# A change to a kernel

A Trainium2 kernel in raw Bass. Each change is traced through the code before it is run; then its result is given, and at the end why.

## The inputs

From the reference program:

~~~python
D_MODEL = 1024
BATCH = 1
SEQ = 256
DEPTH = 1
PLE_DIM = 256
D_FF = 2816
FFN_RES_WEIGHT = 0.5
NORM_EPS = 1e-6
Q_BLOCK = 128
MLA_HEADS = 8
MLA_NOPE = 64
MLA_ROPE = 32
MLA_QK = MLA_NOPE + MLA_ROPE
MLA_V = 64
Q_LORA = 384
KV_LORA = 256
ROPE_BASE = 10000.0
SB_HEADS = 8
SB_HEAD_DIM = 64
SB_WIDTH = SB_HEADS * SB_HEAD_DIM
MLA_WIDTH = MLA_HEADS * MLA_V
COL_CQ = Q_LORA
COL_CKV = KV_LORA
COL_KROPE = MLA_ROPE
COL_SB = 3 * SB_WIDTH
COL_GATES = 2 * D_MODEL
IN_COLS = COL_CQ + COL_CKV + COL_KROPE + COL_SB + COL_GATES
SPLITS = list(np.cumsum([COL_CQ, COL_CKV, COL_KROPE, COL_SB])[:])
DEPTH_2 = 2
N_A_LAYERS = DEPTH_2 // 2
N_B_LAYERS = DEPTH_2 - N_A_LAYERS
N_HEADS = 16
HEAD_DIM = 64
N_KV_GROUPS = 4
HEADS_PER_GROUP = N_HEADS // N_KV_GROUPS
D_FF_2 = 4 * D_MODEL
CONV_WIDTH = 3
CMP_BLOCK = 32
CMP_STRIDE = 16
SEL_BLOCK = 64
SEL_TOP_N = 16
WINDOW = 512
PHI_HIDDEN = 256
N_BUCKETS = 32
MAX_DISTANCE = 128
EPS = 1e-6
NEG_INF = -1e30
FORCED_SCORE = 1e9
def setup_inputs(seed=0):
    out = dict(first_inputs(seed))
    for name, value in second_inputs(seed + 1).items():
        if name != "x":
            out[name + "_2"] = value
    return out
def setup_inputs(seed=0):
    import zlib
    import numpy as np
    out = dict(_drawn_inputs(seed))
    spreads = {}
    factors = {'ffn1_norm': 5.319,
     'mix_norm': 4.787,
     'q_latent_norm': 8.0,
     'kv_latent_norm': 8.0,
     'q_head_norm': 8.0,
     'k_head_norm': 8.0,
     'ffn2_norm': 16.116,
     'ple_norm': 200.0,
     'kv_norm_2': 10.466,
     'cmp_pe_k_2': 200.0,
     'cmp_pe_v_2': 155.781,
     'rel_bias_2': 9.742,
     'norm_mix_2': 3.404,
     'norm_mlp_2': 8.0,
     'p': 5.334,
     'w_ple_gate': 7.445,
     'w_ple_proj': 5.198}
    for name, (base, spread) in spreads.items():
        noise = np.random.default_rng([zlib.crc32(name.encode()), seed]).standard_normal(out[name].shape)
        drawn = base * np.exp(spread * noise) if base else spread * noise
        out[name] = __import__('jax').numpy.asarray(drawn.astype(out[name].dtype))
    for name, factor in factors.items():
        out[name] = (out[name] * factor).astype(out[name].dtype)
    return out
~~~

## The kernel

This version passes the check below. Parts that the changes do not touch are left out, as marked.

~~~python
from contextlib import ExitStack
import numpy as np
import concourse.bass as bass
from concourse import mybir
F32 = mybir.dt.float32
F32R = mybir.dt.float32r
BF16 = mybir.dt.bfloat16
I32 = mybir.dt.int32
ALU = mybir.AluOpType
ACT = mybir.ActivationFunctionType
AX = mybir.AxisListType
P = 128
S = 256
D = 1024
KT = D // P
# ... lines 16 to 23 left out
QK = NOPE + ROPE
NCMP = S // 16 - 1
NVALID0 = 7
G_HEADS = 16
# ... lines 28 to 44 left out
PC, _at = {}, 0
for _name, _n in _pieces:
    PC[_name] = _at
# ... lines 48 to 63 left out
ACC, TURN, SUMS = 0, 4, 7
# ... lines 65 to 75 left out
class Steps:
    def __init__(self, eng, sem):
        self.eng, self.sem, self.n = eng, sem, 0
    def inc(self, ins):
        ins.then_inc(self.sem, 1)
        self.n = self.n + 1
    def wait(self):
        self.eng.wait_ge(self.sem, self.n)
    def done(self, ins):
        self.inc(ins)
        self.wait()
def program(nc, x_t, p_t, positions, weights, small, consts, rel_bias, bias_rows, bias_skew, out):
    with ExitStack() as ctx:
        def sb(name, shape, dt=F32):
            return ctx.enter_context(nc.sbuf_tensor(name, shape, dt))
        def sem(name):
            return ctx.enter_context(nc.semaphore(name))
        bank = ctx.enter_context(nc.psum_tensor("bank", [P, 8, 512], F32))
# ... lines 94 to 98 left out
        y_f, y_h, y_l = sb("y_f", [P, KT, S]), sb("y_h", [P, KT, S], F32R), sb("y_l", [P, KT, S], F32R)
# ... lines 100 to 106 left out
        heads = sb("heads", [P, 16, S])
        gate_or_bias = sb("gate_or_bias", [P, 16, S])
        sv = sb("sv", [P, 2, 512])
        mv = sb("mv", [P, 2, 512])
# ... lines 111 to 118 left out
        stat = sb("stat", [P, 64])
        raw_landed = [sem(f"raw_landed{i}") for i in range(RING)]
        hi_split, lo_split, chunk_used = sem("hi_split"), sem("lo_split"), sem("chunk_used")
        x_in, small_in, con_in, relb_in, pos_in, p_in = (
            sem("x_in"), sem("small_in"), sem("con_in"), sem("relb_in"), sem("pos_in"), sem("p_in"))
        setup = sem("setup")
        sq_ready, ss_ready, ms_ready, r0_ready = sem("sq_ready"), sem("ss_ready"), sem("ms_ready"), sem("r0_ready")
        op_hi, op_lo = sem("op_hi"), sem("op_lo")
        ffn_sig, hid_full, hid_hi, hid_lo = sem("ffn_sig"), sem("hid_full"), sem("hid_hi"), sem("hid_lo")
        acc_ready, h_upd, drained = sem("acc_ready"), sem("h_upd"), sem("drained")
        dve_step, act_step = sem("dve_step"), sem("act_step")
        ab_ready, sum_ready, r_ready, rt_mm, conv_full = (
            sem("ab_ready"), sem("sum_ready"), sem("r_ready"), sem("rt_mm"), sem("conv_full"))
        rope_ang, rope_sin = sem("rope_ang"), sem("rope_sin")
        sv_done, qk_raw, ss_head = sem("sv_done"), sem("qk_raw"), sem("ss_head")
        r_head, bc_ready, normed, rot_ready, rope_cos, roped = (
            sem("r_head"), sem("bc_ready"), sem("normed"), sem("rot_ready"), sem("rope_cos"), sem("roped"))
        m_scores, m_max, m_exp, m_prob, m_pt, m_ptc, m_pv = (
            sem("m_scores"), sem("m_max"), sem("m_exp"), sem("m_prob"), sem("m_pt"), sem("m_ptc"), sem("m_pv"))
        s_z, s_abs, s_min, s_ln, s_l, s_e, s_x, s_a, s_pv = (
            sem("s_z"), sem("s_abs"), sem("s_min"), sem("s_ln"), sem("s_l"), sem("s_e"), sem("s_x"), sem("s_a"),
            sem("s_pv"))
        merged_done = sem("merged_done")
        ple_sig = sem("ple_sig")
        bias_ready, bias_out, bias_in = sem("bias_ready"), sem("bias_out"), sem("bias_in")
        bias_mm = sem("bias_mm")
        gates_done, ple_raw, g_raw = sem("gates_done"), sem("ple_raw"), sem("g_raw")
# ... lines 146 to 151 stand in the diff
        y_ready, stored = sem("y_ready"), sem("stored")
        def col(name, i=0, n=1):
            return par[:, SM[name] + i:SM[name] + i + n]
        def cst(name, n, i=0):
            return con[:, CN[name] + i:CN[name] + i + n]
        ident = cst("ident", P)
        flat = lambda t: t[:, :, :].rearrange("p a b -> p (a b)")
        x_flat, sq_flat, y_flat = flat(x_f), flat(sq), flat(y_f)
        x_hf, x_lf = flat(x_h), flat(x_l)
        two = lambda ap: ap.rearrange("p (a b) -> p a b", a=2)
        r_two = r_sb[:, :].rearrange("p (a b) -> p a b", a=1).to_broadcast([P, 2, S])
        hidden = {"ffn1": (y_h[:, 0:4, :], y_l[:, 0:4, :]), "ffn2": (x_h[:, 2:6, :], x_l[:, 2:6, :]),
                  "mlp0": (y_h[:, 0:6, :], y_l[:, 0:6, :]), "mlp1": (y_h[:, 0:6, :], y_l[:, 0:6, :])}
        m_p = [x_flat[:, 384 * i:384 * i + 384] for i in range(2)]
        m_t = [x_flat[:, 768 + 384 * i:1152 + 384 * i] for i in range(2)]
# ... lines 167 to 184 stand in the diff
        def _(sp):
            sp.dma_start(h[:, :, :], x_t).then_inc(x_in, 16)
            sp.dma_start(par[:, :], small).then_inc(small_in, 16)
            for c in range(RING):
                sp.dma_start(raw[:, c, :], weights[c]).then_inc(raw_landed[c], 16)
            sp.dma_start(con[:, :], consts).then_inc(con_in, 16)
            sp.dma_start(relb[0:32, :], rel_bias).then_inc(relb_in, 16)
            sp.dma_start(pos_i[64:96, :], positions.partition_broadcast(32)).then_inc(pos_in, 16)
# ... lines 193 to 201 left out
        def _(pool):
            for n, (t, value) in enumerate(((ones[:, :], 1.0), (zeros[:, :], 0.0), (v_pad[:, :, :], 0.0),
                                            (relb[32:33, :], NEG))):
                if n >= 1:
                    pool.wait_ge(setup, n)
                nc.gpsimd.memset(t, value).then_inc(setup, 1)
            pool.wait_ge(setup, 4)
            for p in range(8):
# ... lines 210 to 213 left out
                y = heads[64:96, 2 * p:2 * p + 2, :]
                cos = rope_tab[64:96, 0:1, :].to_broadcast([32, 2, S])
                nc.gpsimd.tensor_tensor(v_pad[64:96, :, 0:S], y, cos, ALU.mult).then_inc(rope_cos, 1)
            pool.wait_ge(roped, 8)
            nc.gpsimd.memset(v_pad[:, :, 0:2], 0.0).then_inc(setup, 1)
# ... lines 219 to 221 left out
            pool.dma_start(bass.AP(tensor=bias_skew, offset=0, ap=[[P * SKEW, G_HEADS], [SKEW, P], [1, LINE]]),
                           bass.AP(tensor=bias_rows, offset=0, ap=[[LINE, G_HEADS], [0, P], [1, LINE]])
                           ).then_inc(bias_out, 16)
            pool.wait_ge(bias_out, 32)
            pool.wait_ge(m_pv, 2 * HEADS)
            pool.dma_start(heads[:, 0:2, :], p_t).then_inc(p_in, 16)
            pool.wait_ge(merged_done, UPDATES)
            toeplitz = bass.AP(tensor=bias_skew, offset=P - 1, ap=[[LINE, P], [P * SKEW, G_HEADS], [1, S]])
# ... lines 230 to 235 stand in the diff
            def split(c, s, turn):
                act.wait_ge(raw_landed[s], 16 * turn)
                nc.scalar.activation(w_hi[:, s, :], raw[:, s, :], ACT.Copy).then_inc(hi_split, 1)
            def nxt(c):
                if c + RING < N_CHUNKS:
                    act.wait_ge(chunk_used, c + 1)
                    split(c + RING, c % RING, (c + RING) // RING + 1)
            def nxt_in(c0, j, i, step):
# ... lines 244 to 249 left out
            def hi(dst, src, full_sem=None, full_value=None, free=None):
                if full_sem is not None:
                    act.wait_ge(full_sem, full_value)
                if free is not None:
                    act.wait_ge(chunk_used, free)
                nc.scalar.activation(dst, src, ACT.Copy).then_inc(op_hi, 1)
            def gained_hi(dst, src, name, a, b):
                for t in range(a, b):
                    ins = nc.scalar.activation(dst[:, t - a, :], src[:, t - a, :], ACT.Copy, scale=col(name, t))
                ins.then_inc(op_hi, 1)
            def rsqrt(name, rows=slice(0, P)):
                nc.scalar.preload_act_table_set("natural_log_exp_and_others")
                act.wait_ge(ms_ready, NO[name] + 1)
                st.done(nc.scalar.activation(t_a[rows, :], t_m[rows, :], ACT.Ln))
                nc.scalar.activation(t_exp[rows, :], t_a[rows, :], ACT.Exp, scale=-0.5).then_inc(r0_ready, 1)
            def operand(name, dst, free=None, chunks=()):
                for j in range(4):
# ... lines 267 to 273 left out
                    gained_hi(dst[:, 2 * j:2 * j + 2, :], h[:, 2 * j:2 * j + 2, :], name, 2 * j, 2 * j + 2)
# ... lines 275 to 282 left out
            def norm(name, dst, free=None, chunks=(), last_chunk=None):
                operand(name, dst, free, chunks)
# ... lines 285 to 288 left out
            def ffn(name):
                c0, b = C[name], HID[name]
                hid_h = hidden[name][0]
                def hid(slot, f, value, used=None):
# ... lines 293 to 295 left out
                    nc.scalar.activation(hid_h[:, slot + f, :], hid_f[:, f, :], ACT.Copy).then_inc(hid_hi, 1)
# ... lines 297 to 314 left out
            def mlp(name):
                c0, b = C[name], HID[name]
                hid_h = hidden[name][0]
                def hid(slot, value, used=None):
# ... lines 319 to 321 left out
                    nc.scalar.activation(hid_h[:, 2 * slot:2 * slot + 2, :], hid_f[:, :, :],
                                         ACT.Copy).then_inc(hid_hi, 1)
# ... lines 324 to 366 left out
            for p in range(8):
                dst = sq if p < 4 else x_f
# ... lines 369 to 375 left out
            def m_front(hd):
                act.wait_ge(m_max, hd + 1)
                for q in range(2):
                    c = slice(0, 128) if q == 0 else slice(128, 384)
                    o = 4 * (hd % 2) + q
                    nc.scalar.activation(m_p[hd % 2][:, c], m_p[hd % 2][:, c], ACT.Exp, scale=float(QK) ** -0.5,
                                         bias=stat[:, 8 + o:9 + o], accum_out=stat[:, 16 + o:17 + o]).then_inc(m_exp, 1)
            for hd in range(HEADS + 1):
                if hd < HEADS:
# ... lines 385 to 390 left out
                    nc.scalar.activation(s_t2, s_t1, ACT.Ln, bias=1.0).then_inc(s_ln, 1)
                    m_front(hd)
                if hd >= 1:
                    act.wait_ge(s_x, hd)
                    nc.scalar.activation(s_p[(hd - 1) % 2], s_p[(hd - 1) % 2], ACT.Exp).then_inc(s_a, 1)
# ... lines 396 to 405 left out
            for j in range(4):
                if j == 2:
                    nxt(C["branch"])
                    nxt(C["branch"] + 1)
                hi(x_h[:, 2 * j:2 * j + 2, :], x_f[:, 2 * j:2 * j + 2, :], merged_done, j + 1)
            nxt(C["branch"] + 2)
            nxt(C["branch"] + 3)
            w = C["w_out"]
            norm("ffn2", y_h, C["branch"] + 4, (w, w + 1, w + 2), w + 3)
            hi(x_h[:, 0:2, :], heads[:, 0:2, :], p_in, 16)
            ffn("ffn2")
            norm("ple", y_h, C["ple_proj"] - 1, (), C["ple_proj"] - 1)
# ... lines 418 to 430 left out
            with act.Fori(0, 4) as i:
# ... lines 432 to 435 left out
                nc.scalar.activation(y_h[:, bass.ds(i * 2, 2), :], y_f[:, bass.ds(i * 2, 2), :], ACT.Copy).then_inc(op_hi, 1)
# ... lines 437 to 443 left out
            for j in range(4):
                gained_hi(y_h[:, 2 * j:2 * j + 2, :], h[:, 2 * j:2 * j + 2, :], "mix1", 2 * j, 2 * j + 2)
            for j in range(1, 6):
                nxt(c + j)
            hi(x_hf[:, 0:960], y_flat[:, 0:960], blk_ready, 4, C["nsa_q"])
            hi(x_hf[:, 960:1920], y_flat[:, 960:1920], blk_ready, 8)
# ... lines 450 to 452 left out
            nc.scalar.activation(nsa_g[:, :, :], nsa_g[:, :, :], ACT.Sigmoid).then_inc(g_sig, 1)
            nxt(C["nsa_gate"])
            for j in range(4):
                if j % 2 == 1:
                    act.wait_ge(chunk_used, C["phi"] + j + 1)
                    nc.scalar.activation(t_exp[:, 0:120], bank[:, SUMS, 0:120], ACT.Sigmoid).then_inc(phi_sig, 1)
                    act.wait_ge(phi_hid, j // 2 + 1)
# ... lines 460 to 482 stand in the diff
            squares("final")
            rsqrt("final")
        @block.vector
        def _(dve):
            st = Steps(dve, dve_step)
            V = nc.vector
            def split(s, count):
                dve.wait_ge(hi_split, count)
                V.tensor_tensor(w_lo[:, s, :], raw[:, s, :], w_hi[:, s, :].bitcast(F32), ALU.subtract).then_inc(lo_split, 1)
# ... lines 492 to 500 left out
            def lo(dst, src, hi_part):
                made[0] += 1
                dve.wait_ge(op_hi, made[0])
                V.tensor_tensor(dst, src, hi_part.bitcast(F32), ALU.subtract).then_inc(op_lo, 1)
            def rsqrt(name, ss, rows=slice(0, P), width=D, r_out=None, last=None):
                dve.wait_ge(ss_ready, NO[name] + 1)
                V.tensor_scalar(t_m[rows, :], ss, 1.0 / width, EPS, ALU.mult, ALU.add).then_inc(ms_ready, 1)
                dve.wait_ge(r0_ready, NO[name] + 1)
                st.done(V.tensor_tensor(t_a[rows, :], t_exp[rows, :], t_exp[rows, :], ALU.mult))
                st.done(V.scalar_tensor_tensor(out=t_a[rows, :], in0=t_a[rows, :], scalar=-0.5, in1=t_m[rows, :],
                                               op0=ALU.mult, op1=ALU.mult))
                ins = V.scalar_tensor_tensor(out=r_out, in0=t_a[rows, :], scalar=1.5, in1=t_exp[rows, :],
                                             op0=ALU.add, op1=ALU.mult)
                if last is None:
                    st.done(ins)
                else:
                    ins.then_inc(last, 1)
            def gained_lo(dst, src, hi_part, name, a, b):
                made[0] += 1
                dve.wait_ge(op_hi, made[0])
                for t in range(a, b):
                    ins = V.scalar_tensor_tensor(out=dst[:, t - a, :], in0=src[:, t - a, :], scalar=col(name, t),
                                                 in1=hi_part[:, t - a, :].bitcast(F32), op0=ALU.mult,
                                                 op1=ALU.subtract)
                ins.then_inc(op_lo, 1)
            def operand_piece(name, d_h, d_l, j):
                assert made[0] == PC[name] + j
                a = slice(2 * j, 2 * j + 2)
                gained_lo(d_l[:, a, :], h[:, a, :], d_h[:, a, :], name, 2 * j, 2 * j + 2)
            def sum_tiles(name):
                dve.wait_ge(sq_ready, SQ[name] + 2)
                st.done(V.tensor_tensor(sq[:, 0:2, :], sq[:, 0:2, :], sq[:, 2:4, :], ALU.add))
# ... lines 533 to 536 left out
                V.tensor_tensor(sq[:, 0, :], sq[:, 0, :], sq[:, 1, :], ALU.add).then_inc(sum_ready, 1)
            def update_piece(scale, j):
                hj = h[:, 2 * j:2 * j + 2, :]
                V.scalar_tensor_tensor(out=hj, in0=two(bank[:, ACC + j, :]), scalar=scale, in1=hj, op0=ALU.mult,
                                       op1=ALU.add).then_inc(h_upd, 1)
# ... lines 542 to 566 left out
            def ffn(name):
                c0, b = C[name], HID[name]
                hid_h, hid_l = hidden[name]
                def swiglu(f, count, used):
                    dve.wait_ge(chunk_used, used)
                    V.tensor_tensor(t_ab[:, :, :], two(bank[:, TURN + f, :]), r_two, ALU.mult).then_inc(ab_ready, 1)
# ... lines 573 to 576 left out
                def hid(slot, f, count):
                    dve.wait_ge(hid_hi, count)
                    V.tensor_tensor(hid_l[:, slot + f, :], hid_f[:, f, :], hid_h[:, slot + f, :].bitcast(F32),
                                    ALU.subtract).then_inc(hid_lo, 1)
# ... lines 581 to 598 left out
            def mlp(name):
# ... lines 600 to 607 left out
                def hid(slot, count):
                    dve.wait_ge(hid_hi, count)
                    V.tensor_tensor(hid_l[:, 2 * slot:2 * slot + 2, :], hid_f[:, :, :],
                                    hid_h[:, 2 * slot:2 * slot + 2, :].bitcast(F32), ALU.subtract).then_inc(hid_lo, 1)
# ... lines 612 to 681 left out
            V.tensor_tensor(sq[:, 0, :], sq[:, 0, :], sq[:, 2, :], ALU.add).then_inc(sum_ready, 1)
            dve.wait_ge(sq_ready, SQ["c_kv"] + 1)
            V.tensor_tensor(sq[:, 3, :], sq[:, 3, :], sq[:, 4, :], ALU.add).then_inc(sum_ready, 1)
# ... lines 685 to 710 left out
            V.tensor_copy(heads[64:96, 8:16, :], k_rope[0:ROPE, :].rearrange("p (a b) -> p a b", a=1).to_broadcast([ROPE, 8, S])).then_inc(qk_raw, 1)
            for t in range(2):
                b = two(bank[:, 4 + t, :])
                for e in range(2):
                    k = heads[0:NOPE, 8 + 4 * t + e:8 + 4 * t + e + 3:2, :]
                    rows = slice(64 * e, 64 * e + 64)
                    V.tensor_tensor(k, b[rows], lat_two[1][rows], ALU.mult).then_inc(qk_raw, 1)
            for t in range(2):
                V.tensor_scalar(mv[:, t, :], bank[:, 6 + t, :], r_tok[:, 1, t:t + 1], None, ALU.mult).then_inc(qk_raw, 1)
# ... lines 720 to 729 left out
            def rope(p):
# ... lines 731 to 738 left out
                V.tensor_tensor(y, hid_f[64:96, :, :], v_pad[64:96, :, 0:S], ALU.add).then_inc(roped, 1)
# ... lines 740 to 750 left out
            for hd in range(HEADS + 1):
                o = 4 * (hd % 2)
                if hd < HEADS:
# ... lines 754 to 765 left out
                    st.wait()
                    V.tensor_scalar(stat[:, 8 + o:10 + o], stat[:, o:o + 2], -float(QK) ** -0.5, None,
                                    ALU.mult).then_inc(m_max, 1)
                if hd >= 1:
# ... lines 770 to 772 left out
                    V.tensor_tensor(s_p[(hd - 1) % 2], bank[:, 3, 0:384], cst("sb_neg", 384), ALU.add).then_inc(s_x, 1)
# ... lines 774 to 777 left out
                if hd < HEADS:
# ... lines 779 to 786 left out
                    V.tensor_tensor(lm, lm, s_m.rearrange("p (a b) -> p a b", a=3)[:, 0:3:2, :],
                                    ALU.subtract).then_inc(s_l, 1)
# ... lines 789 to 798 left out
            for half in range(2):
                for t in range(2):
                    m = 4 * half + t
                    j = 2 * half + t
                    dve.wait_ge(chunk_used, C["branch"] + 2 * half + 1)
# ... lines 804 to 807 left out
                    dve.wait_ge(chunk_used, C["branch"] + 2 * half + 2)
                    st.done(V.tensor_tensor(sq[:, 0:2, :], two(bank[:, m + 2, :]), gate[:, 8 + 2 * j:10 + 2 * j, :], ALU.mult))
                    V.tensor_tensor(x_f[:, 2 * j:2 * j + 2, :], hid_f[:, :, :], sq[:, 0:2, :],
                                    ALU.add).then_inc(merged_done, 1)
# ... lines 812 to 823 left out
            for j in range(4):
                y, hj = y_f[:, 2 * j:2 * j + 2, :], h[:, 2 * j:2 * j + 2, :]
                dve.wait_ge(chunk_used, c + j + 1)
                V.tensor_tensor(y, two(bank[:, ACC + j, :]), r_two, ALU.mult).then_inc(ple_raw, 1)
# ... lines 828 to 831 left out
                V.tensor_tensor(hj, hj, y, ALU.add).then_inc(h_upd, 1)
# ... lines 833 to 839 left out
            dve.wait_ge(setup, 5)
            with dve.Fori(0, 4) as i:
                c0 = C["conv_in"]
                st.n = i * 8 + n
                for j in range(2):
                    dve.wait_ge(chunk_used, i * 3 + (c0 + j + 1))
                    V.tensor_tensor(t_ab[:, :, :], two(bank[:, TURN + j, :]), r_two, ALU.mult).then_inc(drained, 1)
# ... lines 847 to 849 left out
                    for k in range(3):
                        tap = 2 - k
                        w = par[:, bass.ds(i * 2 + (SM["conv_w"] + 8 * tap + j), 1)]
                        src = v_pad[:, j, tap:tap + S]
# ... lines 854 to 859 left out
                V.tensor_tensor(t_ab[:, :, :], two(bank[:, TURN + 2, :]), r_two, ALU.mult).then_inc(drained, 1)
# ... lines 861 to 863 left out
                dve.wait_ge(op_hi, i + (PC["conv"] + 1))
                V.tensor_tensor(y_l[:, bass.ds(i * 2, 2), :], y_f[:, bass.ds(i * 2, 2), :],
                                y_h[:, bass.ds(i * 2, 2), :].bitcast(F32), ALU.subtract).then_inc(op_lo, 1)
# ... lines 867 to 875 left out
            for w in range(2):
# ... lines 877 to 879 left out
                V.tensor_tensor(t_ab[:, :, :], two(bank[:, TURN + w, :]), r_two, ALU.mult).then_inc(kv_done, 1)
                dve.wait_ge(kv_done, w + 1)
                pe = col("pe_k" if w == 0 else "pe_v", 0, 16)
                for half in range(2):
                    for e in range(2):
                        rows = slice(64 * half, 64 * half + 64)
                        src = t_ab[64 * e:64 * e + 64, :, :].rearrange("p a (n l) -> p l a n", l=16)
                        dst = y_flat[rows, 960 * w:960 * w + 960].rearrange("p (l g n) -> p l g n", l=16, g=4)
                        for t in range(2):
                            ins = V.tensor_tensor(dst[:, :, 2 * t + e, :], src[:, :, t, half:half + NCMP],
                                                  pe[rows, :].rearrange("p (l n) -> p l n", n=1).to_broadcast([64, 16, NCMP]),
                                                  ALU.add)
                        ins.then_inc(blk_ready, 1)
                nxt(C["kv_raw"] + w)
                for j in range(2 * w, 2 * w + 2):
                    operand_piece("mix1", y_h, y_l, j)
            for w in range(2):
                dve.wait_ge(chunk_used, C["k_att"] + w + 1)
                V.tensor_tensor((n_ks, n_kw)[w], two(bank[:, (6, 0)[w], :]), r_two, ALU.mult).then_inc(kv_done, 1)
                nxt(C["k_att"] + w)
            dve.wait_ge(rt_mm, 2)
            st.done(V.tensor_copy(r_tok[:, 0, :], bank[:, SUMS, 0:256:128]))
# ... lines 902 to 907 left out
            lo(x_lf[:, 0:960], y_flat[:, 0:960], x_hf[:, 0:960])
            lo(x_lf[:, 960:1920], y_flat[:, 960:1920], x_hf[:, 960:1920])
            for j in range(4):
                dve.wait_ge(chunk_used, C["nsa_q"] + j + 1)
                V.scalar_tensor_tensor(out=n_q[:, 2 * j:2 * j + 2, :], in0=two(bank[:, TURN + j % 3, :]), scalar=0.125,
                                       in1=r_two, op0=ALU.mult, op1=ALU.mult).then_inc(q_done, 1)
                nxt(C["nsa_q"] + j)
            dve.wait_ge(chunk_used, C["nsa_gate"] + 1)
            for t in range(2):
                ins = V.tensor_scalar(nsa_g[:, t, :], bank[:, SUMS, t * 48:t * 48 + 48], r_tok[:, 0, t:t + 1], None,
                                      ALU.mult)
            ins.then_inc(g_raw, 1)
            nxt(C["nsa_gate"])
# ... lines 921 to 928 stand in the diff
                dve.wait_ge(phi_sig, w + 1)
                V.tensor_tensor(cmp_hid[:, w, :, :], bank[:, SUMS, 0:120].rearrange("p (a b) -> p a b", a=2),
                                t_exp[:, 0:120].rearrange("p (a b) -> p a b", a=2), ALU.mult).then_inc(phi_hid, 1)
            for j in range(1, 4):
# ... lines 933 to 977 stand in the diff
            finish("mlp1", 1.0, "final", None, None)
            factor("final")
            for t in range(KT):
                ins = V.scalar_tensor_tensor(out=x_f[:, t, :], in0=h[:, t, :], scalar=col("final", t),
                                             in1=r_sb[:, :], op0=ALU.mult, op1=ALU.mult)
                if t % 2 == 1:
                    ins.then_inc(y_ready, 1)
        @block.tensor
        def _(pe):
            mm = nc.tensor.matmul
            def product(out_, s, c, m, hi_, lo_, start, stop, **kw):
                mm(out_, w_hi[:, s, c:c + m], hi_, start=start, stop=False, **kw)
                mm(out_, w_hi[:, s, c:c + m], lo_, start=False, stop=False, **kw)
                return mm(out_, w_lo[:, s, c:c + m], hi_, start=False, stop=stop, **kw)
            def arrived(count):
                pe.wait_ge(lo_split, count)
            def pair(s, bk, hi_, lo_, pieces=None):
# ... lines 995 to 1000 left out
                for p in range(KT // 2):
                    pe.wait_ge(op_lo, pieces + p + 1)
# ... lines 1003 to 1007 left out
            def tokens(s, bk, width, kts, hi_, lo_, base, first, last_):
                for t in range(2):
                    for n, k in enumerate(kts):
                        tok = slice(t * P, t * P + P)
# ... lines 1012 to 1016 left out
                        mm(o, a, wh, start=first and n == 0, stop=False, **kw)
                        mm(o, a, wl, start=False, stop=False, **kw)
                        ins = mm(o, b, wh, start=False, stop=last_ and n == len(kts) - 1, **kw)
                return ins
            def sum_squares(count, bk=SUMS, tile=0):
                pe.wait_ge(sum_ready, count)
                mm(bank[:, bk, 0:S], ones[:, :], sq[:, tile, :], start=True, stop=True).then_inc(ss_ready, 1)
            def transposed_factors(c, *srcs):
                pe.wait_ge(r_ready, c)
                for n, src in enumerate(srcs):
                    for t in range(2):
                        ins = nc.tensor.transpose(bank[:, SUMS, 256 * n + P * t:256 * n + P * t + P],
                                                  src[:, P * t:P * t + P], ident)
                ins.then_inc(rt_mm, 1)
# ... lines 1031 to 1033 left out
            def down(s, hid, slot, last=False):
                for o in range(KT):
                    for f in range(2):
                        ins = product(bank[:, ACC + o // 2, (o % 2) * S:(o % 2) * S + S], s, f * D + o * P, P,
                                      hid[0][:, slot + f, :], hid[1][:, slot + f, :], False, last,
                                      skip_group_check=True)
                    if last and o in (1, 3, 5):
                        ins.then_inc(acc_ready, 1)
                ins.then_inc(chunk_used, 1)
            def ffn(name, piece, x_h, x_l, norm_no):
                c0, b = C[name], HID[name]
                if name == "ffn1":
                    pe.wait_ge(setup, 4)
# ... lines 1047 to 1154 left out
            for hd in range(16):
                p = hd // 2
                pe.wait_ge(sq_ready, SQ["head"] + p + 1)
                src = (sq if p < 4 else x_f)[0:QK, 2 * (p % 4) + hd % 2, :]
                pick = con[0:QK, CN["pick"] + 15 - hd:CN["pick"] + 31 - hd]
                ins = mm(bank[0:16, 0, 0:S], pick, src, start=hd == 0, stop=hd == 15)
            ins.then_inc(ss_ready, 1)
# ... lines 1162 to 1169 left out
            for p in range(8):
                if p >= 6:
                    pe.wait_ge(roped, p - 5)
                for e in range(2):
                    hd = 2 * p + e
                    row = con[0:16, CN["ident"] + hd:CN["ident"] + hd + 1].to_broadcast([16, QK])
                    ins = mm(bank[0:QK, bcb(p), e * S:e * S + S], row, t_b[0:16, :], start=True, stop=True)
                ins.then_inc(bc_ready, 1)
# ... lines 1178 to 1183 left out
            for hd in range(HEADS + 1):
                if hd < HEADS:
# ... lines 1186 to 1189 left out
                    mm(bank[:, 0, 128:384], q[:, 128:256], k, start=True, stop=True).then_inc(m_scores, 1)
# ... lines 1191 to 1195 left out
                    mm(bank[:, 1, 256:384], k[:, 128:256], q[:, 128:256], start=True, stop=True).then_inc(s_z, 1)
                    gate_unit(8 + hd)
                if hd >= 1:
# ... lines 1199 to 1210 left out
                    mm(e[:, 128:256], ones[:, :], s_lm[:, 256:384], start=False, stop=True, **kw).then_inc(s_e, 1)
                    pe.wait_ge(m_prob, g + 1)
                    mp, b2 = m_p[g % 2], bank[:, 2, :]
                    for blk in range(3):
                        ins = nc.tensor.transpose(b2[:, blk * P:blk * P + P], mp[:, blk * P:blk * P + P], ident)
                    ins.then_inc(m_pt, 1)
                    cols = slice(g * 64, g * 64 + 64)
                    ob = 4 + g // 2 % 2
                    pe.wait_ge(m_ptc, g + 1)
                    if g >= 4 and g % 2 == 0:
                        pe.wait_ge(op_lo, PC["o"] + g // 2 - 1)
                    om, mt = bank[r, ob, 0:S], m_t[g % 2]
                    mm(om, mv[:, 0, cols], mt[:, 0:256], start=True, stop=False).then_inc(m_pv, 1)
                    mm(om[:, 128:256], mv[:, 1, cols], mt[:, 256:384], start=False, stop=True).then_inc(m_pv, 1)
# ... lines 1225 to 1227 left out
                    mm(os[:, 128:256], sv[:, 1, cols], sp_[:, 256:384], start=False, stop=True).then_inc(s_pv, 1)
            for half in range(2):
                for w in range(2):
                    c = C["branch"] + 2 * half + w
                    arrived(c + 1)
                    pe.wait_ge(op_lo, PC["o"] + 4)
                    for o in range(4):
                        dst = bank[:, 4 * half + 2 * w + o // 2, (o % 2) * S:(o % 2) * S + S]
# ... lines 1236 to 1249 left out
            for j in range(1, 4):
# ... lines 1251 to 1254 left out
                pair(c % RING, j, y_h, y_l).then_inc(chunk_used, 1)
            c = C["conv_in"]
            for j in range(3):
                arrived(c + j + 1)
                pair((c + j) % RING, TURN + j, x_h, x_l, PC["mix0"] if j == 0 else None).then_inc(chunk_used, 1)
# ... lines 1260 to 1266 left out
            project("conv_out", range(4), y_h, y_l, PC["conv"])
            mlp("mlp0", PC["mlp0"], 8)
            project("kv_raw", [TURN], x_h, x_l, PC["kv"])
# ... lines 1270 to 1280 left out
            for j in range(4):
# ... lines 1282 to 1289 left out
                pair(c % RING, TURN + j % 3, y_h, y_l, PC["mix1"] if j == 0 else None).then_inc(chunk_used, 1)
            arrived(C["nsa_gate"] + 1)
            tokens(C["nsa_gate"] % RING, lambda t: bank[:, SUMS, t * 48:t * 48 + 48], 48, range(KT), y_h, y_l, 0,
                   True, True).then_inc(chunk_used, 1)
            for w in range(2):
                for half in range(2):
                    c = C["phi"] + 2 * w + half
                    arrived(c + 1)
                    pe.wait_ge(op_lo, PC["blk_k"] + w + 1)
# ... lines 1299 to 1308 left out
                    last.then_inc(chunk_used, 1)
            pe.wait_ge(phi_hid, 2)
            kw = dict(skip_group_check=True)
            for g in range(4):
                e = g % 2
                for k in range(2):
                    mm(bank[64 * e:64 * e + 64, 3, (g // 2) * 16:(g // 2) * 16 + NCMP],
                       col("phi_k2", k * 64, 64), cmp_hid[:, 0, k, g * NCMP:(g + 1) * NCMP],
# ... lines 1317 to 1370 stand in the diff
            mlp("mlp1", PC["mlp1"], 10)
            sum_squares(11)
NSA_ORDER = [(2 * (t // 4) + e) * 4 + t % 4 for t in range(8) for e in range(2)]
def make_constants():
    c = np.zeros((P, N_CONST), np.float32)
    def put(name, a, row=0):
        c[row:row + a.shape[0], CN[name]:CN[name] + a.shape[1]] = a
    i, j = np.arange(P)[:, None], np.arange(P)[None, :]
    put("ident", np.eye(P, dtype=np.float32))
# ... lines 1380 to 1402 left out
def pack_weights(w):
    chunks = []
    def add(a):
# ... lines 1406 to 1409 left out
    def rows(a, kt=None):
        return a.reshape(-1, P, a.shape[1]).transpose(1, 0, 2)
    def pairs(a):
        for n in range(0, a.shape[1], 256):
            add(rows(a[:, n:n + 256]))
    def ffn(w_in, w_out):
        n = FF * P
        up = lambda f: add(rows(np.concatenate([w_in[:, f * P:f * P + P], w_in[:, n + f * P:n + f * P + P]], 1)))
        down = lambda i: add(rows(w_out[256 * i:256 * i + 256]))
# ... lines 1419 to 1509 left out
~~~

## The check

Each version is built for the chip and then run in the instruction-level simulator with its race detector on. The run must end, and the outputs must be finite and agree with the reference within bounds. A version can fail by a data race, a semaphore race, a deadlock, NaN or inf, wrong values, a read of memory that it has not written, or a refusal by the build. The simulator fills memory that was never written with NaN and refuses most reads of bytes that still belong to an earlier tile.

## Change 1, to the kernel above

~~~diff
--- before.py
+++ after.py
@@ -146,6 +146,8 @@
         kv_done, blk_ready = sem("kv_done"), sem("blk_ready")
         phi_sig, phi_hid, phi_mm, cmp_done = sem("phi_sig"), sem("phi_hid"), sem("phi_mm"), sem("cmp_done")
         q_done, g_sig = sem("q_done"), sem("g_sig")
+        c_scores, c_sub, c_exp, c_prob, c_pt, c_ptc = (
+            sem("c_scores"), sem("c_sub"), sem("c_exp"), sem("c_prob"), sem("c_pt"), sem("c_ptc"))
         n_scores, n_max, n_exp, n_prob, n_pt, n_ptc, n_ptd, n_pv = (
             sem("n_scores"), sem("n_max"), sem("n_exp"), sem("n_prob"), sem("n_pt"), sem("n_ptc"), sem("n_ptd"),
             sem("n_pv"))
@@ -167,18 +169,25 @@
         s_t1 = x_flat[:, 1536:1920]
         s_t2, s_m, s_lm = (sq_flat[:, 384 * i:384 * i + 384] for i in range(3))
         s_p = [sq_flat[:, 1152 + 384 * i:1536 + 384 * i] for i in range(2)]
-        v_cmp = mv[0:16, 0, 0:256]
+        v_cmp = mv[:, 0, 0:64]
+        c_stat = mv[:, 1, 128:256].rearrange("p (a q h) -> p a q h", a=4, q=2)
         k_cmp = mv[:, 1, 0:32].rearrange("p (a b) -> p a b", a=2)
         nsa_g = mv[:, 1, 32:128].rearrange("p (a b) -> p a b", a=2)
         cmp_hid = sv[:, 0, 0:240].rearrange("p (w k n) -> p w k n", w=2, k=2)
         n_pa = [x_flat[:, 512 * i:512 * i + 512] for i in range(2)]
-        n_pb = [x_flat[:, 1024 + 288 * i:1312 + 288 * i] for i in range(2)]
-        n_t = [sq_flat[:, 1024 * i:1024 * i + 1024] for i in range(2)]
+        n_pb = [x_flat[:, 1024 + 256 * i:1280 + 256 * i] for i in range(2)]
+        n_t = [sq_flat[:, 768 * i:768 * i + 768] for i in range(2)]
+        c_p = y_flat[:, 0:1024].rearrange("p (q t g n) -> p q t g n", q=2, t=4, g=4)
+        c_t = y_flat[:, 1024:2048]
+        c_n = (NVALID0, NCMP)
         sb_q, sb_k = y_f[:, 0:4, :], y_f[:, 4:8, :]
         gate = gate_or_bias
         lat_raw = heads[:, 0:5, :]
         n_q, n_ks, n_kw, n_vs, n_vw = heads[:, 0:8, :], heads[:, 8:10, :], heads[:, 10:12, :], heads[:, 12:14, :], heads[:, 14:16, :]
         k_rope = t_b
+        def n_parts(k):
+            pa, pb = n_pa[k % 2], n_pb[k % 2]
+            return pa[:, 0:256], pa[:, 256:512], pb[:, 0:128], pb[:, 128:256]
         bcb = lambda p: p % 6
         block = ctx.enter_context(nc.Block())
         @block.sync
@@ -230,6 +239,8 @@
             pool.dma_start(gate_or_bias[:, :, :], toeplitz).then_inc(bias_in, 16)
             pool.wait_ge(bias_in, 16)
             pool.wait_ge(p_in, 16)
+            pool.wait_ge(op_lo, PC["blk_v"] + 1)
+            nc.gpsimd.memset(y_flat[:, 0:1024], 0.0).then_inc(setup, 1)
         @block.scalar
         def _(act):
             st = Steps(act, act_step)
@@ -460,23 +471,31 @@
                 if j < 3:
                     nxt(C["phi"] + j)
             nxt(C["phi"] + 3)
-            for hd in range(G_HEADS + 1):
-                if hd >= 1:
-                    o = (hd - 1) % 2
-                    act.wait_ge(n_pt, 2 * (hd - 1) + 1)
-                    if hd >= 3:
-                        act.wait_ge(n_pv, hd - 2)
-                    nc.scalar.activation(n_t[o][:, 0:512], bank[:, 6, :], ACT.Copy).then_inc(n_ptc, 1)
-                if hd < G_HEADS:
-                    act.wait_ge(n_max, hd + 1)
-                    pa, pb, o = n_pa[hd % 2], n_pb[hd % 2], 24 * (hd % 2)
-                    for k, ap in enumerate((pa[:, 0:256], pa[:, 256:512], pb[:, 0:128], pb[:, 128:256],
-                                            pb[:, 256:256 + NVALID0], pb[:, 272:272 + NCMP])):
-                        nc.scalar.activation(ap, ap, ACT.Exp, bias=stat[:, o + 6 + k:o + 7 + k],
-                                             accum_out=stat[:, o + 12 + k:o + 13 + k]).then_inc(n_exp, 1)
-                if hd % 4 == 0 and hd >= 4:
-                    m = hd // 4 - 1
-                    hi(y_h[:, 2 * m:2 * m + 2, :], two(bank[:, m, :]), n_pv, hd)
+            nc.scalar.preload_act_table_set("natural_log_exp_and_others")
+            for k in range(G_HEADS + 1):
+                if k >= 1:
+                    act.wait_ge(n_pt, 2 * k - 1)
+                    if k >= 3:
+                        act.wait_ge(n_pv, k - 2)
+                    nc.scalar.activation(n_t[(k - 1) % 2][:, 0:512], bank[:, 6, :], ACT.Copy).then_inc(n_ptc, 1)
+                if k == 2:
+                    act.wait_ge(c_pt, 1)
+                    nc.scalar.activation(c_t[:, 512:1024], bank[:, 3, :], ACT.Copy).then_inc(c_ptc, 1)
+                if k < G_HEADS:
+                    act.wait_ge(n_max, k + 1)
+                    o = 16 * (k % 2)
+                    for m, ap in enumerate(n_parts(k)):
+                        nc.scalar.activation(ap, ap, ACT.Exp, bias=stat[:, o + 4 + m:o + 5 + m],
+                                             accum_out=stat[:, o + 8 + m:o + 9 + m]).then_inc(n_exp, 1)
+                if k == 0:
+                    for q in range(2):
+                        c = c_p[:, q, :, :, 0:c_n[q]]
+                        act.wait_ge(c_sub, q + 1)
+                        nc.scalar.activation(c, c, ACT.Exp).then_inc(c_exp, 1)
+                if k % 4 == 2 and k >= 6:
+                    m = k // 4 - 1
+                    hi(y_h[:, 2 * m:2 * m + 2, :], two(bank[:, m, :]), n_pv, 4 * m + 4)
+            hi(y_h[:, 6:8, :], two(bank[:, 3, :]), n_pv, G_HEADS)
             w = C["nsa_out"]
             norm("mlp1", x_h, w, (w, w + 1, w + 2), w + 3)
             mlp("mlp1")
@@ -921,8 +940,6 @@
             dve.wait_ge(g_sig, 1)
             g0 = nsa_g[:, 0, 0:48:3]
             st.done(V.tensor_scalar(g0, g0, cst("has_any", 1), None, ALU.mult))
-            for o in range(2):
-                st.done(V.memset(n_pb[o][:, 256 + NVALID0:272], 0.0))
             for w in range(2):
                 if w == 1:
                     nxt(C["phi"])
@@ -933,45 +950,71 @@
                 nxt(C["phi"] + j)
             dve.wait_ge(phi_mm, 1)
             V.tensor_copy(k_cmp[:, :, 0:NCMP], bank[:, 3, 0:32].rearrange("p (a b) -> p a b", a=2)[:, :, 0:NCMP]).then_inc(cmp_done, 1)
-            V.tensor_copy(v_cmp[0:NCMP, :], bank[0:NCMP, 3, 64:320]).then_inc(cmp_done, 1)
+            for g in range(4):
+                rows = slice(32 * g, 32 * g + NCMP)
+                ins = V.tensor_copy(v_cmp[rows, :], bank[rows, 3, 64:128])
+            ins.then_inc(cmp_done, 1)
             dve.wait_ge(bias_in, 16)
+            c_max, c_sum, c_rec, c_fac = (c_stat[:, m, :, :] for m in range(4))
+            by_head = lambda ap: ap.rearrange("p (t g) -> p t g", t=4)
             for k in range(G_HEADS + 1):
-                o = 24 * (k % 2)
+                o = 16 * (k % 2)
                 if k < G_HEADS:
                     head = NSA_ORDER[k]
                     bias = gate_or_bias[:, head, :]
-                    pa, pb = n_pa[k % 2], n_pb[k % 2]
                     dve.wait_ge(n_scores, k + 1)
                     if k >= 2:
                         dve.wait_ge(n_pt, 2 * (k - 1))
                     a, b = bank[:, 4, :], bank[:, 5, :]
-                    for m, (dst, src, bs) in enumerate((
-                            (pa[:, 0:256], a[:, 0:256], bias), (pa[:, 256:512], a[:, 256:512], bias),
-                            (pb[:, 0:128], b[:, 0:128], bias[:, 128:256]), (pb[:, 128:256], b[:, 128:256], bias[:, 128:256]),
-                            (pb[:, 256:256 + NVALID0], b[:, 256:256 + NVALID0], bias[:, 159:256:16]),
-                            (pb[:, 272:272 + NCMP], b[:, 272:272 + NCMP], bias[:, 31:256:16]))):
-                        st.inc(V.tensor_tensor_reduce(dst, src, bs, 1.0, -3e38, ALU.add, ALU.max,
-                                                      stat[:, o + m:o + m + 1]))
+                    for m, (dst, src) in enumerate(zip(n_parts(k), (a[:, 0:256], a[:, 256:512], b[:, 0:128],
+                                                                    b[:, 128:256]))):
+                        st.inc(V.tensor_tensor_reduce(dst, src, bias if m < 2 else bias[:, 128:256], 1.0, -3e38,
+                                                      ALU.add, ALU.max, stat[:, o + m:o + m + 1]))
                     st.wait()
-                    V.tensor_scalar(stat[:, o + 6:o + 12], stat[:, o:o + 6], -1.0, None, ALU.mult).then_inc(n_max, 1)
+                    V.tensor_scalar(stat[:, o + 4:o + 8], stat[:, o:o + 4], -1.0, None, ALU.mult).then_inc(n_max, 1)
+                if k == 0:
+                    dve.wait_ge(c_scores, 1)
+                    dve.wait_ge(setup, 6)
+                    for q in range(2):
+                        c = c_p[:, q, :, :, 0:c_n[q]]
+                        src = bank[:, q, :].rearrange("p (t g n) -> p t g n", t=4, g=4)[:, :, :, 0:c_n[q]]
+                        first = (159, 31)[q]
+                        bs = gate_or_bias[:, :, first:256:16].rearrange("p (g t) n -> p t g n", g=4)
+                        st.done(V.tensor_tensor(c, src, bs, ALU.add))
+                        st.done(V.tensor_reduce(by_head(c_max[:, q, :]), c, AX.X, ALU.max))
+                        mx = c_max[:, q, :].rearrange("p (t g n) -> p t g n", t=4, n=1).to_broadcast([P, 4, 4, c_n[q]])
+                        V.tensor_tensor(c, c, mx, ALU.subtract).then_inc(c_sub, 1)
                 if k >= 1:
                     dve.wait_ge(n_pt, 2 * k)
                     if k >= 3:
                         dve.wait_ge(n_pv, k - 2)
-                    V.tensor_copy(n_t[(k - 1) % 2][:, 512:768], bank[:, 7, 0:256])
-                    V.tensor_copy(n_t[(k - 1) % 2][0:NCMP, 768:1024], bank[0:NCMP, 7, 256:512]).then_inc(n_ptd, 1)
+                    V.tensor_copy(n_t[(k - 1) % 2][:, 512:768], bank[:, 7, 0:256]).then_inc(n_ptd, 1)
+                if k == 2:
+                    dve.wait_ge(c_pt, 1)
+                    V.tensor_copy(c_t[:, 0:512], bank[:, 2, :]).then_inc(c_ptc, 1)
                 if k < G_HEADS:
-                    dve.wait_ge(n_exp, 6 * k + 6)
-                    st.done(V.reciprocal(stat[:, o + 18:o + 24], stat[:, o + 12:o + 18]))
-                    for m, (q, branch) in enumerate(((1, 1), (1, 2), (0, 1), (0, 2), (0, 0), (1, 0))):
-                        gcol = nsa_g[:, q, 3 * head + branch:3 * head + branch + 1]
-                        ap = (pa[:, 0:256], pa[:, 256:512], pb[:, 0:128], pb[:, 128:256],
-                              pb[:, 256:256 + NVALID0], pb[:, 272:272 + NCMP])[m]
-                        ins = V.tensor_scalar(ap, ap, stat[:, o + 18 + m:o + 19 + m], gcol, ALU.mult, ALU.mult)
+                    dve.wait_ge(n_exp, 4 * k + 4)
+                    st.done(V.reciprocal(stat[:, o + 12:o + 16], stat[:, o + 8:o + 12]))
+                    for m, ap in enumerate(n_parts(k)):
+                        gcol = nsa_g[:, 1 - m // 2, 3 * head + 1 + m % 2:3 * head + 2 + m % 2]
+                        ins = V.tensor_scalar(ap, ap, stat[:, o + 12 + m:o + 13 + m], gcol, ALU.mult, ALU.mult)
                     ins.then_inc(n_prob, 1)
-                if k % 4 == 0 and k >= 4:
+                if k == 1:
+                    dve.wait_ge(c_exp, 2)
+                    for q in range(2):
+                        c = c_p[:, q, :, :, 0:c_n[q]]
+                        st.done(V.tensor_reduce(by_head(c_sum[:, q, :]), c, AX.X, ALU.add))
+                    st.done(V.reciprocal(c_rec, c_sum))
+                    for q in range(2):
+                        g0 = nsa_g[:, q, 0:48:3].rearrange("p (g t) -> p t g", g=4)
+                        st.done(V.tensor_tensor(by_head(c_fac[:, q, :]), by_head(c_rec[:, q, :]), g0, ALU.mult))
+                        c = c_p[:, q, :, :, 0:c_n[q]]
+                        fac = c_fac[:, q, :].rearrange("p (t g n) -> p t g n", t=4, n=1).to_broadcast([P, 4, 4, c_n[q]])
+                        V.tensor_tensor(c, c, fac, ALU.mult).then_inc(c_prob, 1)
+                if k % 4 == 2 and k >= 6:
                     m = k // 4 - 1
                     lo(y_l[:, 2 * m:2 * m + 2, :], two(bank[:, m, :]), y_h[:, 2 * m:2 * m + 2, :])
+            lo(y_l[:, 6:8, :], two(bank[:, 3, :]), y_h[:, 6:8, :])
             project_out("nsa_out", "mlp1", x_h, x_l)
             factor("mlp1")
             mlp("mlp1")
@@ -1317,54 +1360,65 @@
                        start=k == 0, stop=k == 1, **kw)
             for g in range(4):
                 for k in range(2):
-                    ins = mm(bank[0:NCMP, 3, 64 + g * 64:128 + g * 64], cmp_hid[:, 1, k, g * NCMP:(g + 1) * NCMP],
+                    ins = mm(bank[32 * g:32 * g + NCMP, 3, 64:128], cmp_hid[:, 1, k, g * NCMP:(g + 1) * NCMP],
                              col("phi_v2", k * 64, 64), start=k == 0, stop=k == 1, **kw)
             ins.then_inc(phi_mm, 1)
             pe.wait_ge(q_done, 4)
             pe.wait_ge(kv_done, 8)
-            pe.wait_ge(cmp_done, 2)
-            pe.wait_ge(g_sig, 1)
-            for kk in range(G_HEADS + 1):
-                if kk < G_HEADS:
-                    if kk >= 1:
-                        pe.wait_ge(n_max, kk)
-                    t, e = kk // 2, kk % 2
+            T = nc.tensor.transpose
+            b6, b7 = bank[:, 6, :], bank[:, 7, :]
+            for k in range(G_HEADS + 2):
+                if k < G_HEADS:
+                    if k >= 1:
+                        pe.wait_ge(n_max, k)
+                    t, e = k // 2, k % 2
                     r, j = slice(64 * e, 64 * e + 64), t // 4
-                    q0, q1 = n_q[r, t, 0:128], n_q[r, t, 128:256]
-                    a, b = bank[:, 4, :], bank[:, 5, :]
-                    mm(a[:, 0:256], q1, n_ks[r, j, :], start=True, stop=True)
-                    mm(a[:, 256:512], q1, n_kw[r, j, :], start=True, stop=True)
-                    mm(b[:, 0:128], q0, n_ks[r, j, 0:128], start=True, stop=True)
-                    mm(b[:, 128:256], q0, n_kw[r, j, 0:128], start=True, stop=True)
-                    mm(b[:, 256:256 + NVALID0], q0, k_cmp[r, j, 0:NVALID0], start=True, stop=True)
-                    mm(b[:, 272:272 + NCMP], q1, k_cmp[r, j, 0:NCMP], start=True, stop=True).then_inc(n_scores, 1)
-                if kk >= 1:
-                    g = kk - 1
-                    pa, pb, nt = n_pa[g % 2], n_pb[g % 2], n_t[g % 2]
-                    pe.wait_ge(n_prob, g + 1)
-                    if g >= 1:
-                        pe.wait_ge(n_ptc, g)
-                        pe.wait_ge(n_ptd, g)
-                    T = nc.tensor.transpose
-                    b6, b7 = bank[:, 6, :], bank[:, 7, :]
+                    keys = heads[r, 8 + j:12:2, :]
+                    mm(bank[:, 4, :], n_q[r, t, 128:256], keys, start=True, stop=True)
+                    mm(bank[:, 5, 0:256], n_q[r, t, 0:128], keys[:, :, 0:128], start=True,
+                       stop=True).then_inc(n_scores, 1)
+                if k == 0:
+                    pe.wait_ge(cmp_done, 2)
+                    for kk in range(G_HEADS):
+                        t, e = kk // 2, kk % 2
+                        r, at = slice(64 * e, 64 * e + 64), (t % 4) * 128 + (2 * (t // 4) + e) * 32
+                        for q in range(2):
+                            ins = mm(bank[:, q, at:at + c_n[q]], n_q[r, t, P * q:P * q + P],
+                                     k_cmp[r, t // 4, 0:c_n[q]], start=True, stop=True)
+                    ins.then_inc(c_scores, 1)
+                if 1 <= k <= G_HEADS:
+                    pa, pb = n_pa[(k - 1) % 2], n_pb[(k - 1) % 2]
+                    pe.wait_ge(n_prob, k)
+                    if k >= 2:
+                        pe.wait_ge(n_ptc, k - 1)
+                        pe.wait_ge(n_ptd, k - 1)
                     T(b6[:, 0:128], pb[:, 0:128], ident)
                     T(b6[:, 128:256], pa[:, 0:128], ident)
                     T(b6[:, 256:384], pb[:, 128:256], ident)
                     T(b6[:, 384:512], pa[:, 256:384], ident).then_inc(n_pt, 1)
                     T(b7[:, 0:128], pa[:, 128:256], ident)
-                    T(b7[:, 128:256], pa[:, 384:512], ident)
-                    T(b7[0:NCMP, 256:384], pb[:, 256:256 + NCMP], ident)
-                    T(b7[0:NCMP, 384:512], pb[:, 272:272 + NCMP], ident).then_inc(n_pt, 1)
+                    T(b7[:, 128:256], pa[:, 384:512], ident).then_inc(n_pt, 1)
+                if k == 2:
+                    for q in range(2):
+                        pe.wait_ge(c_prob, q + 1)
+                        for t in range(4):
+                            at = (t % 2) * S + q * P
+                            ins = T(bank[:, 2 + t // 2, at:at + P],
+                                    y_flat[:, 512 * q + 128 * t:512 * q + 128 * t + 128], ident)
+                    ins.then_inc(c_pt, 1)
+                    pe.wait_ge(c_ptc, 2)
+                if k >= 2:
+                    g = k - 2
+                    nt = n_t[g % 2]
                     t, e = g // 2, g % 2
                     grp = 2 * (t // 4) + e
-                    cols = slice(64 * grp, 64 * grp + 64)
-                    r, oc = slice(64 * e, 64 * e + 64), (t % 2) * S
-                    o = bank[r, t // 2, oc:oc + S]
+                    cols, own = slice(64 * grp, 64 * grp + 64), slice(32 * grp, 32 * grp + NCMP)
+                    o = bank[64 * e:64 * e + 64, t // 2, (t % 2) * S:(t % 2) * S + S]
                     pe.wait_ge(n_ptc, g + 1)
                     mm(o, n_vs[:, 0, cols], nt[:, 0:256], start=True, stop=False)
                     mm(o, n_vw[:, 0, cols], nt[:, 256:512], start=False, stop=False)
+                    mm(o, v_cmp[own, :], c_t[own, (t % 4) * S:(t % 4) * S + S], start=False, stop=False)
                     pe.wait_ge(n_ptd, g + 1)
-                    mm(o, v_cmp[0:NCMP, cols], nt[0:NCMP, 768:1024], start=False, stop=False)
                     mm(o[:, 128:256], n_vs[:, 1, cols], nt[:, 512:640], start=False, stop=False)
                     mm(o[:, 128:256], n_vw[:, 1, cols], nt[:, 640:768], start=False, stop=True).then_inc(n_pv, 1)
             project("nsa_out", range(4), y_h, y_l, PC["o_nsa"])
~~~

### Trace

1. The diff, hunk by hunk.
- Semaphores: adds `c_scores`, `c_sub`, `c_exp`, `c_prob`, `c_pt`, `c_ptc`.
- Views: `v_cmp` becomes `mv[:, 0, 0:64]`; `c_stat` takes `mv[:, 1, 128:256]`; `n_pb`, `n_t` shrink; `c_p` and `c_t` overlay `y_flat`.
- GpSimd: waits on `op_lo`, zeroes `y_flat[:, 0:1024]`, increments `setup`.
- ScalarE loop: four Exp per head, Exp on `c_p` at k=0, copy of bank 3 at k=2, `hi` moved later.
- VectorE: memset of the `n_pb` pad removed.
- VectorE loop: four `v_cmp` copies, batched compressed softmax, copy of bank 2, `lo` moved later.
- TensorE: phi_v output at partitions 32g of bank 3; waits on `cmp_done` moved and `g_sig` dropped; 32 compressed-score matmuls into banks 0 and 1; eight transposes into banks 2 and 3; PV delayed to k-2.

2. Views. `c_stat` is 128 columns = 4·2·16, clear of `k_cmp` (0:32) and `nsa_g` (32:128). `n_pb[1]` ends at 1536. `n_t[1]` ends at 1536. `c_p` is 2·4·4·n = 1024, so n = 32, and NCMP = 256//16 − 1 = 15 fits. `y_flat` has 2048 columns, which is where `c_t` ends. No new allocation is made.

3. GpSimd memset. Are the readers of `y_flat[:, 0:1024]` finished? The last are `hi(x_hf[:, 960:1920], ...)` and `lo(x_lf[:, 960:1920], ...)`. TensorE waits `op_lo >= PC["blk_k"] + w + 1` for w = 0, 1. The value of `PC["blk_v"]` is in lines left out. Each `lo` waits on `op_hi`, so the second `lo` covers the ScalarE read too. `setup` counts four memsets, a fifth after `roped`, and this one as 6. VectorE has already waited for 5, so `dve.wait_ge(setup, 6)` can be met only by this memset. The pad columns n ≥ `c_n[q]` that the transposes read are therefore written.

4. Counts. `n_exp` rises 4 per head against the wait 4k+4. `n_pt` rises 2 per head. `cmp_done` still totals 2. `c_prob` and `c_sub` rise once per q. `c_ptc` totals 2, one from ScalarE and one from VectorE, and is waited only at the full 2. All agree.

5. Deadlock? TensorE k=0 issues scores, then waits `cmp_done`, which VectorE gives before its loop. VectorE k=0 needs `c_scores` and then `n_exp` 4. ScalarE gives those after `n_max` 1, before its `c_sub` waits. TensorE k=2 waits `n_max` 2, `n_prob` 2 and `c_prob`, all from VectorE k=1, which needs `n_pt` 2 from TensorE k=1. ScalarE and VectorE k=2 wait `n_pt` 3 and 4, then `c_pt`, all issued before TensorE blocks on `c_ptc`. At k=3 ScalarE waits `n_pv` 1, given by PV g=0 at TensorE k=2. At k=16 the wait is `n_pv` 14, given at TensorE k=15. At k=17 PV g=15 needs `n_ptc` 16 from ScalarE k=16. `hi` at k=6 waits `n_pv` 4, given at TensorE k=5. There is no cycle.

6. Dropped `g_sig` wait on TensorE. `nsa_g` is read by VectorE, which keeps `dve.wait_ge(g_sig, 1)`. Bank 7 (SUMS) was last read before `phi_hid` 2, which TensorE waits for. Nothing is lost.

7. Banks 2 and 3 between engines. VectorE read bank 3 for `k_cmp` and `v_cmp` before `cmp_done` 2, which TensorE waits for at k=0, ahead of the k=2 transposes. ScalarE then reads bank 3 while VectorE reads bank 2, different banks. PV into bank 1 starts at g=4, bank 2 at g=8, bank 3 at g=12, all after `c_ptc` 2. PV g=0 overwrites bank 0 after `c_prob`, which follows VectorE's reads of banks 0 and 1. `hi` and `lo` on bank m are ordered by `op_hi`, and PV is then on later banks. These accesses are ordered.

8. phi_v matmuls. The output is `bank[32*g:32*g+15, 3, 64:128]`, starting at 0, 32, 64, 96. These are column tiles with disjoint quadrants, and the Trainium skill, "PSUM — Partial Sum Buffer", allows different column tiles in one bank. `start=True` clears bits, not the `k_cmp` data in columns 0:32. The copies keep source and destination on equal partitions.

9. Layout of the compressed path. The column `at = (t%4)*128 + (2*(t//4)+e)*32` equals (head-in-group, group), matching `"p (t g n)"`. The bias `"p (g t) n -> p t g n"` puts head 4g+t in the same place. `159:256:16` has 7 entries and `31:256:16` has 15. The transpose of block (q, t) puts group g at partitions 32g+n, and `c_t` column t·256 + q·128. PV reads `c_t[own, (t%4)*S:...]`, which agrees. The values would be right.

10. The 32 compressed-score matmuls, run by hand.
- kk=0: e=0, r = 0:64, q=0 → bank 0 columns 0:7; q=1 → bank 1 columns 0:15.
- kk=1: e=1, r = 64:128, q=0 → bank 0 columns 32:39; q=1 → bank 1 columns 32:47.
- kk=2: r = 0:64, bank 0 columns 128:135.
- kk=15: r = 64:128, at = 480, banks 0 and 1.

Both operands, `n_q[r, ...]` and `k_cmp[r, ...]`, start at partition 0 or 64, with K = 64. The Trainium skill, "TensorE: Matmul & The Clock Gate", says the row tile follows the operands' start partition and that matmuls in distinct row groups run concurrently, starting a few nanoseconds apart. Each output here covers all 128 partitions, so every quadrant of the bank.

11. Does anything separate the two row tiles? The loop holds no wait after `pe.wait_ge(cmp_done, 2)`, and the only increment is `ins.then_inc(c_scores, 1)` on the last matmul. The Trainium skill, "PSUM — Partial Sum Buffer", states that different row tiles may not access one bank at once, that software must synchronise them, and that two such writes to one bank × quadrant raise the collision error. Disjoint columns do not help. The one matmul to bank 1 between two bank 0 writes does not order a finish before a start. In the earlier code successive heads with different `r` were split by `pe.wait_ge(n_max, kk)`, which follows the completion of the previous head's matmuls. That wait remains for banks 4 and 5, but the new loop has none. This is an unordered pair of writes to bank 0, met at kk=1.

12. The PV chain. `mm(o, v_cmp[own, :], c_t[own, ...])` has K = 15 starting at partition 32·grp. It sits directly between full-height matmuls into the same `o`, and `pe.wait_ge(n_ptd, g+1)` does not wait on it. A full-height matmul shares its row group with it. This is a weaker suspicion, and it comes later, at k=2.

13. VectorE operands. `tensor_tensor(c, src, bs)` has one PSUM input and three free dims. `tensor_tensor(c, c, mx)` has both SBUF inputs starting at partition 0. Each dependent step follows `st.done`. `c_max`, `c_sum`, `c_rec` and `c_fac` are written before they are read. With the maximum subtracted, each sum is at least 1, so the reciprocal is finite.

14. Weighing. Apart from the value of `PC["blk_v"]`, counts, layout, initialisation and cross-engine waits close on printed lines. The matmuls of step 11 write banks 0 and 1 from row tiles 0 and 64 with no semaphore, on every schedule, at k=0, ahead of the PV suspicion. The forecast is a PSUM bank conflict between row tiles, reported as a data race.

Verdict before the run: it fails with a data race (chance of passing: 35 in 100).

### Result

The version failed with a data race.

~~~text
PsumBankConflict: PSUM bank conflict (core 0): PE WRITE(bank) and the earlier PE WRITE(bank) both use PSUM bank 0, partitions 0-31, and nothing orders them: the earlier instruction is PE instruction #7899 and engine PE is only synchronized with PE instructions through #7896. PSUM collision: two Tensor Engine matmuls from different row tiles (stationary operands at SBUF partitions 0 and 64, tiling mode 64x128) write the same PSUM bank quadrant (partitions 0-127 and 0-127) without ordering. The PE array runs different row tiles of one tiling mode concurrently; on trn2 this is NRT error 1004 (PSUM_COLLISION) at 4 or more fp32 columns per matmul and silently wrong sums at 1-2 columns.
Prior Instruction I-8036 :  PE Matmult wait:S[cmp_done]>=2 out=[dt.float32@bank_set:[[4096, 128], [1, 7]]] in=[dt.float32@mv_set+512:[[1024, 64], [1, 7]], dt.float32@heads_set:[[4096, 64], [1, 128]]] start_tensor_calc=True stop_tensor_calc=True tile_size=(64, 128) tile_position=(0, 0) 
Current Instruction I-8038 :  PE Matmult out=[dt.float32@bank_set+32:[[4096, 128], [1, 7]]] in=[dt.float32@mv_set+66048:[[1024, 64], [1, 7]], dt.float32@heads_set+262144:[[4096, 64], [1, 128]]] start_tensor_calc=True stop_tensor_calc=True tile_size=(64, 128) tile_position=(64, 0) 
~~~

## Trying a fix

Steps 10 and 11 found it: I-8036 is kk=0, `q=0` (row tile 0, 7 columns of bank 0); I-8038 is kk=1 (row tile 64, columns 32:39). Each row tile must finish before the other starts; grouping heads by `e` makes one wait on `c_scores` enough.

~~~diff
--- before.py
+++ after.py
@@ -974,5 +974,5 @@
                     V.tensor_scalar(stat[:, o + 4:o + 8], stat[:, o:o + 4], -1.0, None, ALU.mult).then_inc(n_max, 1)
                 if k == 0:
-                    dve.wait_ge(c_scores, 1)
+                    dve.wait_ge(c_scores, 2)
                     dve.wait_ge(setup, 6)
                     for q in range(2):
@@ -1381,5 +1381,8 @@
                     pe.wait_ge(cmp_done, 2)
                     for kk in range(G_HEADS):
-                        t, e = kk // 2, kk % 2
+                        t, e = kk % 8, kk // 8
+                        if kk == 8:
+                            ins.then_inc(c_scores, 1)
+                            pe.wait_ge(c_scores, 1)
                         r, at = slice(64 * e, 64 * e + 64), (t % 4) * 128 + (2 * (t // 4) + e) * 32
                         for q in range(2):
~~~

The first eight heads use row tile 0, the last eight row tile 64, and the wait between them follows the last matmul of the first group. Columns `at` depend only on `t` and `e`, so the layout holds. VectorE now waits for 2, both groups. TensorE waits only on its own earlier increment, so no cycle appears. The risk left is the K = 15 matmul of step 12, whose tiling mode differs from its neighbours'. Chance of passing: 80 in 100.

The patched version passed the check.

The run confirms that one completion wait between the row tiles, with VectorE waiting for 2, satisfies the check; the patched version was not run on a chip. The patch cures the fault: the compressed-score matmuls of row tile 64 start only after those of row tile 0 have finished. "Each row tile must finish before the other starts" is too strong: that holds only for a shared bank and quadrant, so separate banks would also do.

## Why change 1 failed

The deciding rule comes from the Trainium skill, "PSUM — Partial Sum Buffer": different row tiles must not write one bank × quadrant at once, even at disjoint columns. Before the change, `pe.wait_ge(n_max, kk)` separated heads with different `r`.

A chip would probably be harmed, if the two writes overlap there: that page reports error 1004 at four or more fp32 columns, and these outputs have 7 and 15 (not run).

The trace in hindsight. Step 11 decided the case, on the hand run in step 10.

Step 12 raised a second suspicion, `mm(o, v_cmp[own, :], c_t[own, ...])` between full-height matmuls. The patched version keeps that line and the checker accepts it; the chip was not run. Step 3 rested on the value of `PC["blk_v"]`, which is in left-out lines. The patched version keeps that wait unchanged, so the doubt is settled for the simulator. The counts of steps 4 and 5 hold there too, with `c_scores` now rising to 2.

To carry over. Where matmuls whose operands start at different partitions (here 0 and 64) follow one another, list the PSUM banks that each row tile writes. A bank × quadrant shared by two row tiles of one tiling mode needs a semaphore wait on completion or an explicit drain between their writes, or separate banks or quadrants; disjoint columns are not enough.
